# A change to a kernel

A Trainium2 kernel in raw Bass. Each change is traced through the code before it is run; then its result is given, and at the end why.

## The inputs

From the reference program:

~~~python
D_MODEL = 1024
BATCH = 1
SEQ = 512
DEPTH = 1
DEC_BATCH = 8
DEC_SEQ = 1
PAST_LEN = 4096
PAGE_SIZE = 128
RET_HEADS = 4
RET_DK = 128
RET_DV = 128
RET_WIDTH = RET_HEADS * RET_DV
SSD_HEADS = 8
SSD_HEAD_DIM = 64
SSD_WIDTH = SSD_HEADS * SSD_HEAD_DIM
SSD_GROUPS = 2
SSD_STATE = 128
CONV_WIDTH = 4
CONV_CH = SSD_WIDTH + 2 * SSD_GROUPS * SSD_STATE
MIX_WIDTH = RET_WIDTH + SSD_WIDTH
CHUNK = 128
MEM_TOKENS = 256
X_HEADS = 4
X_HEAD_DIM = D_MODEL // X_HEADS
D_FF = 2816
ROPE_BASE = 10000.0
EPS = 1e-6
Q_END = RET_HEADS * RET_DK
K_END = Q_END + RET_HEADS * RET_DK
V_END = K_END + RET_WIDTH
G_END = V_END + RET_WIDTH
Z_END = G_END + SSD_WIDTH
XBC_END = Z_END + CONV_CH
IN_PROJ_WIDTH = XBC_END + SSD_HEADS
kernel_name = 'hymba_retnet_ssd_macaron_memxattn_step'
~~~

The reference program's inputs, by name, type and shape:

~~~text
x_prompt: float32 [1, 512, 1024]
x_sample: float32 [8, 1, 1024]
mem_prompt: float32 [1, 256, 1024]
state_ret: float32 [1, 8, 4, 128, 128]
state_ssm: float32 [1, 8, 8, 64, 128]
state_conv: float32 [1, 8, 3, 1024]
cache_mem_k: float32 [1, 8, 256, 4, 256]
cache_mem_v: float32 [1, 8, 256, 4, 256]
ffn1_norm: float32 [1, 1024]
ffn1_w1: float32 [1, 1024, 2816]
ffn1_w3: float32 [1, 1024, 2816]
ffn1_w2: float32 [1, 2816, 1024]
mix_norm: float32 [1, 1024]
w_in: float32 [1, 1024, 3592]
ret_gn_gain: float32 [1, 512]
conv_w: float32 [1, 4, 1024]
conv_b: float32 [1, 1024]
dt_bias: float32 [1, 8]
A_log: float32 [1, 8]
D_skip: float32 [1, 8]
ssd_norm: float32 [1, 512]
w_out: float32 [1, 1024, 1024]
x_norm: float32 [1, 1024]
mem_norm: float32 [1, 1024]
w_xq: float32 [1, 1024, 1024]
w_xk: float32 [1, 1024, 1024]
w_xv: float32 [1, 1024, 1024]
w_xo: float32 [1, 1024, 1024]
ffn2_norm: float32 [1, 1024]
ffn2_w1: float32 [1, 1024, 2816]
ffn2_w3: float32 [1, 1024, 2816]
ffn2_w2: float32 [1, 2816, 1024]
final_norm: float32 [1024]
~~~

## The kernel

This version passes the check below. Parts that the changes do not touch are left out, as marked.

~~~python
from contextlib import ExitStack
import numpy as np
import concourse.bass as bass
from concourse import mybir
F32 = mybir.dt.float32
F32R = mybir.dt.float32r
ALU = mybir.AluOpType
ACT = mybir.ActivationFunctionType
AX_X = mybir.AxisListType.X
P = 128
D = 1024
DT = D // P
SEQ = 512
NS = 8
T = NS + SEQ
# ... lines 16 to 24 left out
CH = 128
NCH = SEQ // CH
MEM = 256
MT = MEM // P
XH = 4
# ... lines 30 to 58 left out
NORM_LIST = [("ffn1", 8, T), ("mix", 8, T), ("mem", 8, MEM), ("ssd", 5, T), ("x", 8, T), ("ffn2", 8, T),
# ... lines 60 to 87 left out
def tables():
    half = 64
    inv = (10000.0 ** (-np.arange(half) / half)).astype(np.float32)
    pos = np.concatenate([np.full(NS, 4096.0), np.arange(SEQ)]).astype(np.float32)
    ang = (inv[:, None] * pos[None, :]).astype(np.float32)
# ... lines 93 to 114 left out
def build(nc, A):
    ctx = ExitStack()
    with ctx:
# ... lines 118 to 167 left out
        q_t, att_p, oa_lo = region("q", HT4, [("q_t", [P, HR, T])], [("att_p", [P, 2, XH * MEM])],
# ... lines 169 to 173 left out
        g_t, ret_lo, pick_q_hi, qr_hi, att_0 = region("g", HT4, [("g_t", [P, HR, T])],
# ... lines 175 to 177 left out
                                                             [("att_0", [P, XH, SEQ])])
        z_t, ssd_lo, att_1 = region("z", HT4, [("z_t", [P, 4, T])], [("ssd_lo", [P, 4, T])],
                                    [("att_1", [P, XH, SEQ])])
        ret_s, c_ret, mem_t, mem_k, ob_lo = region("h", HT4,
                                            [("ret_s", [P, 2, HR * P]), ("c_ret", [P, 2 * HR * CH + HR])],
                                            [("mem_t", [P, 8, MEM])], [("mem_k", [P, 8, MEM])],
                                            [("ob_lo", [P, 4, T])])
        (v_t, ret_w, ret_k, ret_qd, rope, conv_in,
# ... lines 186 to 188 left out
         cache, s_rows, s_stat, y_out) = region("scratch", 6528,
                         [("v_t", [P, NCH, HR * P]), ("ret_w", [P, HR * CH]), ("ret_k", [P, HR * P]),
# ... lines 191 to 198 left out
                         [("cache", [P, 3, 2048]), ("s_rows", [NS * XH, MEM]), ("s_stat", [NS * XH, 4])],
# ... lines 200 to 215 left out
        decay = sb("decay", [P, 2, NCH * HS], F32, mix)
        att_s = sb("att_s", [P, 2, 3 * XH], F32, mix)
# ... lines 218 to 228 left out
        def m_tile(t, k):
            return flat(t)[:, k * MEM:(k + 1) * MEM]
# ... lines 231 to 235 left out
        pick_h = flat(x_hi)[0:LOW + HR, DT * MEM:DT * MEM + HR * P].rearrange("p (h c) -> p h c", h=HR)
        inv_parts = flat(x_lo)[0:LOW + HR, DT * MEM:DT * MEM + T]
        inv_hi, inv_lo = inv_parts[0:HR, :], inv_parts[LOW:LOW + HR, :]
        pick_r = flat(x_hi)[0:LOW + NS * XH, 0:NS * XH * P].rearrange("p (r c) -> p r c", r=NS * XH)
        sr = flat(x_lo)[0:LOW + NS * XH, 0:MEM]
# ... lines 241 to 362 left out
        def row_tiles(w):
            if w == MEM:
                return [(t * P, P, t * P) for t in range(MT)]
            return [(NS + c * CH, CH, c * CH) for c in range(NCH)] + [(0, NS, SEQ)]
# ... lines 367 to 381 left out
        def norm_diag_dve(name):
            root, inv, n = row_parts(name)
            r = NORM_AT[name]
            nc.vector.wait_ge(row_std_done, r + 1)
            nc.vector.reciprocal(inv, root).then_inc(row_inv_done, 1)
            nc.vector.wait_ge(row_inv_done, r + 1)
            nc.vector.tensor_tensor(diag[:, 0:n, :], ident.unsqueeze(1).to_broadcast([P, n, P]),
                                    inv.unsqueeze(2).to_broadcast([P, n, P]),
# ... lines 390 to 559 left out
        def v4(ap, n=HR):
            return ap.rearrange("p (h c) -> p h c", h=n)
# ... lines 562 to 591 left out
        def token_cols(t):
            return chunk(t) if t < NCH else slice(0, P)
# ... lines 594 to 617 left out
        def v_act():
# ... lines 619 to 626 left out
            for t in range(NCH):
# ... lines 628 to 631 left out
            for r in (0, 2 * LOW):
                ins = nc.scalar.activation(vs[r:r + NS, :], bank(4, rows=NS), ACT.Copy,
                                           scale=row_std[0:NS, 1, NCH:NCH + 1])
# ... lines 635 to 639 left out
        def v_dve():
# ... lines 641 to 646 left out
            do(nc.vector.tensor_tensor(heads(dt_x), heads(bank(5, NDT)),
                                       row_parts("mix")[1].unsqueeze(2).to_broadcast([P, TOKT, HS]), ALU.mult))
            do(nc.vector.tensor_tensor(heads(dt_x), heads(dt_x),
                                       dt_bias.unsqueeze(1).to_broadcast([P, TOKT, HS]), ALU.add))
# ... lines 651 to 653 left out
            nc.vector.scalar_tensor_tensor(out=vs[LOW:LOW + NS, :], in0=bank(4, rows=NS),
                                           scalar=row_std[0:NS, 1, NCH:NCH + 1], in1=f32(vs[0:NS, :]), op0=ALU.mult,
# ... lines 656 to 669 left out
            nc.vector.scalar_tensor_tensor(out=heads(a_dt), in0=heads(dt_r), scalar=-1.0,
                                           in1=a_exp[:, :].unsqueeze(1).to_broadcast([P, TOKT, HS]),
# ... lines 672 to 698 left out
        def ret_a_dve(c):
# ... lines 700 to 703 left out
            nc.vector.tensor_tensor(v4(ret_k[:, :]), v4(bank(5)),
                                    c_ret[:, RET_TABLES:RET_TABLES + HR].unsqueeze(2).to_broadcast([P, HR, P]),
                                    ALU.mult)
            nc.vector.tensor_tensor(v4(ret_qd[:, :]), q_t[:, :, chunk(c)], v4(c_ret[:, HR * CH:2 * HR * CH]),
# ... lines 708 to 719 left out
        def ret_b_act(c):
            nc.scalar.wait_ge(ret_b, c + 1)
            nc.scalar.activation(q_t[:, :, chunk(c)], v4(bank(6)), ACT.Copy).then_inc(ret_y, 1)
# ... lines 723 to 771 left out
        def conv_s_dve():
            do = own_v.do
            taps = xf[:, 0, 0:TAPS * 8 * NS]
            total = xf[:, 1, 0:8 * NS]
            do(nc.vector.tensor_tensor(taps.rearrange("p (x b) -> p x b", b=NS),
                                       conv_s[:, :, :].rearrange("p t (n b) -> p (t n) b", b=NS),
                                       small[:, 0:TAPS * 8].unsqueeze(2).to_broadcast([P, TAPS * 8, NS]), ALU.mult))
            do(nc.vector.tensor_reduce(total, taps.rearrange("p (t x) -> p x t", t=TAPS), AX_X, ALU.add))
            nc.vector.tensor_tensor(total.rearrange("p (n b) -> p n b", b=NS),
                                    total.rearrange("p (n b) -> p n b", b=NS),
                                    conv_b.unsqueeze(2).to_broadcast([P, 8, NS]), ALU.add).then_inc(conv_s_sum, 1)
# ... lines 783 to 789 left out
        def cum_pe():
            nc.tensor.wait_ge(dt_done, 1)
            nc.tensor.wait_ge(ret_w_done, NCH)
            nc.tensor.matmul(bank(4, NCH * HS), upper, a_dt[:, 0:NCH * HS], start=True, stop=True)
            nc.tensor.matmul(bank(4, NCH * HS, NCH * HS), ones, a_dt[:, 0:NCH * HS],
                             start=True, stop=True).then_inc(cum_raw, 1)
        def cum_dve():
            n = NCH * HS
# ... lines 798 to 802 left out
        def cum_act():
            nc.scalar.wait_ge(cum_diff, 1)
            nc.scalar.activation(decay[:, :, :], decay[:, :, :], ACT.Exp).then_inc(decay_done, 1)
            nc.scalar.activation(dt_e[0:NS, 0:HS], a_dt[0:NS, NCH * HS:TOKT * HS], ACT.Exp).then_inc(a_s_exp, 1)
        def ssd_a_pe(c):
            if c == 0:
                nc.tensor.wait_ge(xc_done, 8)
                nc.tensor.wait_ge(cum_diff, 1)
                nc.tensor.wait_ge(ret_y, NCH)
                nc.tensor.wait_ge(ret_s_done, NCH)
# ... lines 813 to 845 left out
        def ssd_a_dve(c):
# ... lines 847 to 850 left out
            nc.vector.tensor_tensor(v4(xdt[:, :], HS), v4(bank(4), HS),
                                    dt_r[:, heads].unsqueeze(2).to_broadcast([P, HS, HP]),
# ... lines 853 to 861 left out
            for g in range(SG):
                w = v4(ssd_l[:, g * 4 * CH:(g + 1) * 4 * CH], 4)
                ins = nc.vector.tensor_tensor(w, bank(5, CH, (SG + g) * CH).unsqueeze(1).to_broadcast([P, 4, CH]), w,
# ... lines 865 to 886 left out
        def ssd_pool(c):
            heads = slice(c * HS, (c + 1) * HS)
            nc.gpsimd.wait_ge(ea_done, c + 1)
            for g in range(SG):
                e = v4(ssd_e[:, g * 4 * CH:(g + 1) * 4 * CH], 4)
                ins = nc.gpsimd.tensor_tensor(e, e, cb[:, SG + g, chunk(c)].unsqueeze(1).to_broadcast([P, 4, CH]),
# ... lines 893 to 897 left out
            nc.gpsimd.tensor_tensor(v4(xdd[:, :], HS), v4(xdt[:, :], HS),
                                    decay[:, 0, heads].unsqueeze(2).to_broadcast([P, HS, HP]),
                                    ALU.mult).then_inc(xdd_done, 1)
            if c:
                nc.gpsimd.wait_ge(ssd_s_done, c)
                nc.gpsimd.tensor_tensor(v4(ssd_sd[:, :], HS), v4(ssd_s[:, :], HS),
                                        decay[:, 1, heads].unsqueeze(2).to_broadcast([P, HS, HP]),
                                        ALU.mult).then_inc(ssd_sd_done, 1)
            if c + 1 < NCH:
                au_pool(c + 1)
        def au_pool(c):
            if c == 0:
                nc.gpsimd.wait_ge(dt_done, 1)
                nc.gpsimd.wait_ge(ret_b, NCH)
            else:
                nc.gpsimd.wait_ge(ssd_a, c)
            nc.gpsimd.tensor_tensor(v4(ssd_au[:, :], HS), upper.unsqueeze(1).to_broadcast([P, HS, CH]),
                                    a_dt[:, c * HS:(c + 1) * HS].unsqueeze(2).to_broadcast([P, HS, CH]),
# ... lines 916 to 990 left out
        def smp_rows_pe():
            nc.tensor.wait_ge(ssd_y, NCH)
            nc.tensor.wait_ge(ssd_s_done, NCH)
# ... lines 994 to 1000 left out
        def decb_pe():
            nc.tensor.wait_ge(dm_done, 1)
            nc.tensor.wait_ge(lmat_raw, NCH)
# ... lines 1004 to 1016 left out
        def smp_rows_dve():
            nc.vector.wait_ge(smp_rows, 1)
            nc.vector.tensor_tensor(v4(y_rows, HS), v4(bank(5, rows=NS), HS),
                                    dt_r[0:NS, NCH * HS:TOKT * HS].unsqueeze(2).to_broadcast([NS, HS, HP]),
# ... lines 1021 to 1068 left out
        def masks_dve():
# ... lines 1070 to 1072 left out
            column = own_column.rearrange("p (a b) -> p a b", a=NS).unsqueeze(1)
            for out, source, n in ((q_mask, q_t[:, :, 0:NS], HR), (c_mask, cb[:, SG:2 * SG, 0:NS], SG)):
                ins = nc.vector.tensor_tensor(out.rearrange("p (h a b) -> p h a b", h=n, a=NS),
                                              source.unsqueeze(3).to_broadcast([P, n, NS, NS]),
                                              column.to_broadcast([P, n, NS, NS]), ALU.mult)
# ... lines 1078 to 1092 left out
        def rs_r_act():
            nc.scalar.wait_ge(y_back, 1)
            nc.scalar.wait_ge(masks_done, 1)
            nc.scalar.activation(q_t[:, :, 0:NS], v4(bank(6, HR * NS)), ACT.Copy).then_inc(rs_r, 1)
# ... lines 1097 to 1103 left out
        def spread_ones(out, rows, n):
            return nc.gpsimd.tensor_tensor(out, fold[0:rows, 0:n].unsqueeze(2).to_broadcast([rows, n, P]),
                                           ones[0:rows, :].unsqueeze(1).to_broadcast([rows, n, P]), ALU.mult)
        def smp_pool():
            def block(p):
# ... lines 1109 to 1115 left out
                nc.gpsimd.tensor_tensor(blocks_hi[:, p % 2, :].rearrange("p (b c) -> p b c", b=n),
                                        f32(source).unsqueeze(1).to_broadcast([R3, n, w]),
                                        own.unsqueeze(2).to_broadcast([R3, n, w]), ALU.mult).then_inc(block_done, 1)
# ... lines 1119 to 1131 left out
            def decay(p):
# ... lines 1133 to 1137 left out
                nc.gpsimd.tensor_tensor(piece, piece,
                                        decb[:, :].rearrange("p (b h) -> p b h", b=NS)[:, 4 * q:4 * q + 4,
                                                                                       4 * g:4 * g + 4]
                                        .unsqueeze(3).to_broadcast([P, 4, 4, HP]), ALU.mult).then_inc(state_decayed, 1)
            nc.gpsimd.wait_ge(vs_done, 1)
            nc.gpsimd.wait_ge(ssd_b, NCH)
            nc.gpsimd.wait_ge(a_s_exp, 1)
            nc.gpsimd.tensor_tensor(dm[:, :].rearrange("p (b h) -> p b h", b=NS),
                                    dt_e[0:NS, 0:HS].unsqueeze(1).to_broadcast([NS, NS, HS]),
                                    eye_s.unsqueeze(2).to_broadcast([NS, NS, HS]), ALU.mult).then_inc(dm_done, 1)
# ... lines 1148 to 1152 left out
            nc.gpsimd.wait_ge(ssd_s_done, NCH)
# ... lines 1154 to 1185 left out
        def gn_s_act():
            nc.scalar.wait_ge(gn_centred, HR + 1)
            nc.scalar.activation(q_t[:, :, 0:NS], v4(bank(6, HR * NS)), ACT.Copy)
            nc.scalar.activation(gn_s[:, :, 0:NS], v4(bank(6, HR * NS)), ACT.Square).then_inc(gn_squared, 1)
# ... lines 1190 to 1249 left out
        def gated_dve(n):
            if n == 0:
                nc.vector.wait_ge(gates_done, 8)
                nc.vector.wait_ge(ssd_y, NCH)
# ... lines 1254 to 1258 left out
        def gated_square_act(n):
# ... lines 1260 to 1263 left out
            else:
                ins = nc.scalar.activation(v4(sq[:, 0, 0:4 * NS]), cx[:, :, 0:NS], ACT.Square)
# ... lines 1266 to 1346 left out
        def xkv_pe():
# ... lines 1348 to 1352 left out
            gemm(W_XK, mem_tiles, x_lo_done, SPLIT0["mem"], width=MEM, after=after)
# ... lines 1354 to 1386 left out
        def xkv_dve():
# ... lines 1388 to 1390 left out
            ssd_b_dve(NCH - 1)
            nc.vector.wait_ge(rstd_done, NORM_AT["mem"] + 1)
            steps = slots("dve")
            for j in range(16):
                st = W_XK if j < 8 else W_XV
                ahead(unit_lo, st, (j % 8) // RING, j % RING)
                if j < 8:
                    nc.vector.wait_ge(unit_done, W_XK.u0 + j + 1)
                    nc.vector.wait_ge(x_lo_done, SPLIT0["mem"] + 8)
                    nc.vector.tensor_tensor(mem_k[:, j, :], bank(2 * (j % 2), MEM), rstd[:, 0:MEM],
# ... lines 1401 to 1424 left out
        inv_done = sem("inv_done")
        pr_done = sem("pr_done")
# ... lines 1427 to 1448 left out
        NROW = NS * XH
# ... lines 1450 to 1457 left out
        def q_rows_act(i):
# ... lines 1459 to 1463 left out
            nc.scalar.activation(qr_hi[0:NS, :], bank(4, MEM, rows=NS), ACT.Copy).then_inc(qr_hi_done, 1)
        def q_rows_dve(i):
            nc.vector.wait_ge(qr_hi_done, i + 1)
            nc.vector.tensor_tensor(qr_hi[LOW:LOW + NS, :], bank(4, MEM, rows=NS), f32(qr_hi[0:NS, :]),
                                    ALU.subtract).then_inc(qr_lo_done, 1)
        def q_spread_pe(i):
# ... lines 1470 to 1472 left out
            for b in range(NS):
                if i and b == 4:
                    nc.tensor.wait_ge(cache_used, 2 * i)
                out = ps[:, 4 * BANK + b * MEM:4 * BANK + (b + 1) * MEM]
                mm = nc.tensor.matmul(out, pick_q_hi[:, b, :], qr_hi[:, :], start=True, stop=True)
                if b % 4 == 3:
                    mm.then_inc(qb_done, 1)
        def s_scores_dve(i):
            for n in (2 * i, 2 * i + 1):
                nc.vector.wait_ge(cache_loaded[n % 3], 16 * (n // 3 + 1))
                nc.vector.wait_ge(qb_done, n + 1)
                for q in range(4):
                    b = 4 * (n % 2) + q
                    for m in range(MT):
                        keys, at = cache[:, n % 3, (q * MT + m) * MEM:(q * MT + m + 1) * MEM], m * NROW + b * XH + i
                        query = ps[:, 4 * BANK + b * MEM:4 * BANK + (b + 1) * MEM]
                        ins = nc.vector.tensor_tensor_reduce(keys, keys, query, 1.0, 0.0,
                                                             ALU.mult, ALU.add, att_c[:, 0, at:at + 1])
                ins.then_inc(cache_used, 1)
        def xq_pe():
            def after(j):
                if j >= 2:
                    (q_spread_pe if j % 2 else q_rows_pe)(j // 2 - 1)
            gemm(W_XQ, x_tiles, x_lo_done, SPLIT0["x"], after=after, norm="x")
        def xq_act():
            for j in range(8):
                ahead(unit_hi, W_XQ, j // RING, j % RING)
                if j >= 2 and j % 2 == 0:
                    q_rows_act(j // 2 - 1)
        def xq_dve():
            for j in range(8):
                nc.vector.wait_ge(unit_done, W_XQ.u0 + j + 1)
                nc.vector.tensor_tensor(two(qx(j)), tile_halves(2 * (j % 2)), two(rstd[:, :]),
                                        ALU.mult).then_inc(pair_free[j % 2], 1)
                ahead(unit_lo, W_XQ, j // RING, j % RING)
                if j >= 2:
                    (s_scores_dve if j % 2 else q_rows_dve)(j // 2 - 1)
        def picks_pool():
            nc.gpsimd.wait_ge(unit_done, W_OUT.u0 + 8)
            nc.gpsimd.memset(f32(qr_hi[:, :]), 0.0).then_inc(picks_made, 1)
            spread_ones(pick_q_hi[:, :, :], LOW + NS, NS).then_inc(picks_made, 1)
        def pick_rows_pool():
            nc.gpsimd.wait_ge(unit_done, W_XQ.u0 + 8)
            spread_ones(pick_r, LOW + NROW, NROW).then_inc(picks_made, 1)
        def score_pe(c):
            b = 2 * (c % 2)
            if c < 2:
                nc.tensor.wait_ge(pair_free[c], W_XO.freed)
            else:
                nc.tensor.wait_ge(ex_done, c - 1)
            if c == 0:
                nc.tensor.wait_ge(pair_free[1], W_XO.freed)
            for i in range(XH):
                out = ps[:, b * BANK + i * MEM:b * BANK + (i + 1) * MEM]
                for d in range(2):
                    mm = nc.tensor.matmul(out, qx(2 * i + d)[:, chunk(c)], mem_k[:, 2 * i + d, :],
                                          start=d == 0, stop=d == 1)
            mm.then_inc(sc_done, 1)
        def att_stats(c):
            return (att_s[:, c % 2, i * XH:(i + 1) * XH] for i in range(3))
        def softmax_dve(c):
            mx, total, inv = att_stats(c)
            b = 2 * (c % 2)
            nc.vector.wait_ge(sc_done, c + 1)
            own_v.do(nc.vector.tensor_reduce(mx, ps[:, b * BANK:(b + 2) * BANK].rearrange("p (i m) -> p i m", i=XH),
                                             AX_X, ALU.max))
            nc.vector.tensor_scalar(mx, mx, -X_SCALE, None, ALU.mult).then_inc(mx_done, 1)
        def softmax_act(c):
            mx, total, inv = att_stats(c)
            b = 2 * (c % 2)
            nc.scalar.wait_ge(mx_done, c + 1)
            if c >= 2:
                nc.scalar.wait_ge(pt_done, c - 1)
            for i in range(XH):
                ins = nc.scalar.activation(att_p[:, c % 2, i * MEM:(i + 1) * MEM],
                                           ps[:, b * BANK + i * MEM:b * BANK + (i + 1) * MEM], ACT.Exp,
                                           bias=mx[:, i:i + 1], scale=X_SCALE, accum_out=total[:, i:i + 1])
            ins.then_inc(ex_done, 1)
        def probs_dve(c):
            mx, total, inv = att_stats(c)
            nc.vector.wait_ge(ex_done, c + 1)
            nc.vector.reciprocal(inv, total).then_inc(inv_done, 1)
        def probs_act(c):
            mx, total, inv = att_stats(c)
            nc.scalar.wait_ge(inv_done, c + 1)
            for i in range(XH):
# ... lines 1559 to 1564 stand in the diff
                nc.tensor.wait_ge(cache_used, NS - 1)
            else:
                nc.tensor.wait_ge(at_done, c)
            for i in range(XH):
                for m in range(MT):
                    mm = nc.tensor.transpose(bank(4 + m, P, i * P), att_p[:, c % 2, i * MEM + m * P:i * MEM + (m + 1) * P],
                                             ident)
            mm.then_inc(pt_done, 1)
        def turned_act(c):
            nc.scalar.wait_ge(pt_done, c + 1)
            if c == 0:
                nc.scalar.wait_ge(qb_done, NS)
            for m, att in enumerate((att_0, att_1)):
                ins = nc.scalar.activation(att[:, :, c * CH:(c + 1) * CH], v4(bank(4 + m)), ACT.Copy)
            ins.then_inc(at_done, 1)
        O_BANKS = (0, 1, 4, 5)
        def o_pe(n):
            i, b = n // 2, O_BANKS[n % 4]
            if n == 0:
                nc.tensor.wait_ge(at_done, NCH)
            if n >= 4:
                nc.tensor.wait_ge(o_lo, n - 3)
            for m, att in enumerate((att_0, att_1)):
                mm = nc.tensor.matmul(bank(b), mem_v[:, m, n * P:(n + 1) * P], att[:, i, :],
                                      start=m == 0, stop=m == 1)
            mm.then_inc(o_done, 1)
        def o_act(n):
            nc.scalar.wait_ge(o_done, n + 1)
            nc.scalar.activation(o_tiles(n)[0][:, NS:T], bank(O_BANKS[n % 4]), ACT.Copy).then_inc(o_hi, 1)
        def o_dve(n):
            nc.vector.wait_ge(o_hi, n + 1)
            hi, lo = o_tiles(n)
            nc.vector.tensor_tensor(lo[:, NS:T], bank(O_BANKS[n % 4]), f32(hi[:, NS:T]), ALU.subtract).then_inc(o_lo, 1)
        def cache_pool():
            picks_pool()
            for i in range(3):
                nc.gpsimd.wait_ge(state_stored[i], 16 * len(range(i, PIECES, 3)))
            for n in range(2 * NS):
                if n >= 3:
# ... lines 1604 to 1609 stand in the diff
            for m in range(MT):
                mm = nc.tensor.transpose(bank(6, P, m * P, rows=NROW), att_c[:, 0, m * NROW:(m + 1) * NROW], ident)
            mm.then_inc(srow_done, 1)
        def s_max_dve():
            nc.vector.wait_ge(srow_done, 1)
            own_v.do(nc.vector.tensor_reduce(s_stat[:, 0:1], bank(6, MEM, rows=NROW), AX_X, ALU.max))
            nc.vector.tensor_scalar(s_stat[:, 0:1], s_stat[:, 0:1], -X_SCALE, None, ALU.mult).then_inc(smx_done, 1)
        def s_exp_act():
            nc.scalar.wait_ge(smx_done, 1)
            nc.scalar.activation(s_rows[:, :], bank(6, MEM, rows=NROW), ACT.Exp, bias=s_stat[:, 0:1], scale=X_SCALE,
                                 accum_out=s_stat[:, 1:2]).then_inc(sex_done, 1)
        def s_probs_dve():
            nc.vector.wait_ge(sex_done, 1)
            own_v.do(nc.vector.reciprocal(s_stat[:, 2:3], s_stat[:, 1:2]))
            nc.vector.tensor_scalar(s_rows[:, :], s_rows[:, :], s_stat[:, 2:3], None, ALU.mult).then_inc(spr_done, 1)
        def s_probs_act():
            nc.scalar.wait_ge(spr_done, 1)
            nc.scalar.wait_ge(unit_done, W_XQ.u0 + 8)
            nc.scalar.activation(sr[0:NROW, :], s_rows[:, :], ACT.Copy).then_inc(sr_hi_done, 1)
        def s_lo_dve():
            nc.vector.wait_ge(sr_hi_done, 1)
            nc.vector.tensor_tensor(sr[LOW:LOW + NROW, :], s_rows[:, :], f32(sr[0:NROW, :]), ALU.subtract).then_inc(sr_lo_done, 1)
        def s_spread_pe(b):
            if b == 0:
                nc.tensor.wait_ge(sr_lo_done, 1)
                nc.tensor.wait_ge(picks_made, 3)
            elif b == 1:
                nc.tensor.wait_ge(ex_done, NCH)
            else:
                nc.tensor.wait_ge(cache_used, NS + b - 1)
            for i in range(XH):
                at = (6 - 4 * (b % 2)) * BANK + i * MEM
                mm = nc.tensor.matmul(ps[:, at:at + MEM], pick_r[:, b * XH + i, :], sr, start=True, stop=True)
            mm.then_inc(ab_done, 1)
        def s_values_dve(b):
            n = NS + b
            nc.vector.wait_ge(cache_loaded[n % 3], 16 * (n // 3 + 1))
            nc.vector.wait_ge(ab_done, b + 1)
            for t in range(DT):
                values, at = cache[:, n % 3, t * MEM:(t + 1) * MEM], (6 - 4 * (b % 2)) * BANK + (t // 2) * MEM
                ins = nc.vector.tensor_tensor_reduce(values, values, ps[:, at:at + MEM], 1.0, 0.0, ALU.mult, ALU.add,
                                                     att_c[:, 1, t * NS + b:t * NS + b + 1])
            ins.then_inc(cache_used, 1)
        def so_act():
            nc.scalar.wait_ge(cache_used, 2 * NS)
            for a, hi in enumerate((oa_hi, ob_hi)):
                ins = nc.scalar.activation(hi[:, :, 0:NS], v4(att_c[:, 1, a * 4 * NS:(a + 1) * 4 * NS]), ACT.Copy)
            ins.then_inc(so_hi, 1)
        def so_dve():
            nc.vector.wait_ge(so_hi, 1)
            for a, (hi, lo) in enumerate(((oa_hi, oa_lo), (ob_hi, ob_lo))):
                ins = nc.vector.tensor_tensor(lo[:, :, 0:NS], v4(att_c[:, 1, a * 4 * NS:(a + 1) * 4 * NS]),
                                              f32(hi[:, :, 0:NS]), ALU.subtract)
            ins.then_inc(so_lo, 1)
        def att_pe():
            score_pe(0)
            q_rows_pe(XH - 1)
            score_pe(1)
            q_spread_pe(XH - 1)
            score_pe(2)
            s_softmax_pe()
            turn_pe(0)
            score_pe(3)
            turn_pe(1)
            s_spread_pe(0)
            turn_pe(2)
            s_spread_pe(1)
            turn_pe(3)
            for n in range(8):
                if n < 6:
                    s_spread_pe(n + 2)
                o_pe(n)
            nc.tensor.wait_ge(so_lo, 1)
        def att_act():
            softmax_act(0)
            q_rows_act(XH - 1)
            probs_act(0)
# ... lines 1687 to 1700 stand in the diff
            so_act()
            o_act(7)
        def att_dve():
            softmax_dve(0)
            q_rows_dve(XH - 1)
            probs_dve(0)
            softmax_dve(1)
            s_scores_dve(XH - 1)
            softmax_dve(2)
            s_max_dve()
            probs_dve(1)
            s_probs_dve()
            s_lo_dve()
            softmax_dve(3)
            probs_dve(2)
            s_values_dve(0)
            probs_dve(3)
            s_values_dve(1)
            for b in range(2, NS):
                s_values_dve(b)
                o_dve(b - 2)
            o_dve(NS - 2)
            so_dve()
            o_dve(NS - 1)
        def final_dve():
            norm_diag_dve("final")
            nc.vector.wait_ge(rstd_done, NORM_AT["final"] + 1)
            nc.vector.wait_ge(unit_done, UNITS)
            for k in range(DT):
                nc.vector.scalar_tensor_tensor(out=y_out[:, k, :], in0=h[:, k, :], scalar=gain("final", k),
                                               in1=rstd[:, :], op0=ALU.mult, op1=ALU.mult).then_inc(xf_done, 1)
        block = ctx.enter_context(nc.Block())
        def load_unit(v, j, src, cols, first=False):
            if not first:
                nc.sync.wait_ge(w_lo, v - RAW + 1)
            nc.sync.dma_start(w_raw[j % RAW][:, 0:cols], src).then_inc(w_loaded[j % RAW], 16)
        @block.sync
        def _(sp):
            sp.dma_start(gains[:, :], A["gains"]).then_inc(gains_loaded, 16)
            for name, st in STAGES.items():
                src = A["w_" + name]
                head = RAW if st.u0 == 0 else 0
                for n in range(head):
                    load_unit(n, n, src[n], st.cols, first=True)
                    if n == 0:
                        for q in range(4):
                            sp.dma_start(h[:, 2 * q:2 * q + 2, :], A["xT"][:, 2 * q:2 * q + 2, :]).then_inc(h_loaded[q], 16)
                    else:
                        sp.dma_start(square[:, :], A["c_square"]).then_inc(square_loaded, 16)
                with sp.Fori(head // 2, st.units // 2) as i:
                    for j in range(2):
                        load_unit(i * 2 + (st.u0 + j), (st.u0 + j) % 2,
                                  src[bass.ds(i * 2 + j, 1)].rearrange("o p c -> (o p) c"), st.cols)
            r = NORM_AT["final"]
            for k in range(0, DT, 2):
                sp.wait_ge(xf_done, MADE0["final"] + k + 2)
                sp.dma_start(A["o_y"][:, k:k + 2, :], y_out[:, k:k + 2, :]).then_inc(y_stored, 16)
            sp.wait_ge(y_stored, 16 * (DT // 2))
        @block.scalar
        def _(act):
            act.sem_inc(pair_free[0], 1)
            act.sem_inc(pair_free[1], 1)
            split_first(0)
            act.wait_ge(gains_loaded, 16)
            for n in range(DT):
                if n % 2 == 0:
                    act.wait_ge(h_loaded[n // 2], 16)
                gained_hi("ffn1", n, h[:, n, :], x_hi[:, n, :])
                norm_square("ffn1", n, h[:, n, :])
                if n in (3, 7):
                    split_first(1 + n // 4)
            act.wait_ge(square_loaded, 16)
            ffn_act("up1", "down1", "ffn1", "mix", 0)
            norm_of_h_act("mix")
            qk_act()
            v_act()
            xbc_act()
            gz_act()
            xkv_act()
            residual_act(W_OUT, "x")
# ... lines 1781 to 1828 left out
        def _(pool):
# ... lines 1830 to 1838 left out
            pool.wait_ge(ret_s_done, NCH)
            pool.dma_start(A["o_ret_p"], ret_s[:, (NCH - 1) % 2, :]).then_inc(ret_stored, 16)
# ... lines 1841 to 1843 left out
            for c in range(NCH):
# ... lines 1845 to 1865 left out
def lay_out(i):
# ... lines 1867 to 1895 left out
    keys = i["cache_mem_k"][0].reshape(2, 4, MT, P, XH, D // XH).transpose(4, 0, 3, 1, 2, 5).reshape(2 * XH, P, -1)
    values = i["cache_mem_v"][0].reshape(NS, MEM, DT, P).transpose(0, 3, 2, 1).reshape(NS, P, DT * MEM)
    a["cache"] = cat([keys, values], 0)
    return a
OUTS = {"o_y": (P, DT, T), "o_ret_p": (P, HR * P), "o_ssm_p": (P, HS * HP), "o_conv_p": (P, 8, TAPS - 1),
        "o_conv_s": (P, TAPS - 1, 8 * NS), "o_ret_s": (HR, P, NS * P), "o_ssm_s": (SG, P, NS * 4 * HP),
        "o_mem_k": (P, DT, MEM), "o_mem_v": (P, MT, D)}
def give(r):
    y = r["o_y"].transpose(2, 1, 0).reshape(T, D)
    return (y[NS:].reshape(1, SEQ, D), y[:NS].reshape(NS, 1, D),
# ... lines 1906 to 1908 left out
            r["o_mem_k"].transpose(2, 1, 0).reshape(1, 1, MEM, XH, D // XH),
            r["o_mem_v"].transpose(1, 0, 2).reshape(1, 1, MEM, XH, D // XH),
# ... lines 1911 to 1925 left out
~~~

## The check

Each version is built for the chip and then run in the instruction-level simulator with its race detector on. The run must end, and the outputs must be finite and agree with the reference within bounds. A version can fail by a data race, a semaphore race, a deadlock, NaN or inf, wrong values, a read of memory that it has not written, or a refusal by the build. The simulator fills memory that was never written with NaN and refuses most reads of bytes that still belong to an earlier tile.

## Change 1, to the kernel above

~~~diff
--- before.py
+++ after.py
@@ -1559,6 +1559,11 @@
                 p = att_p[:, c % 2, i * MEM:(i + 1) * MEM]
                 ins = nc.scalar.activation(p, p, ACT.Copy, scale=inv[:, i:i + 1])
             ins.then_inc(pr_done, 1)
+        def probs_pool(c):
+            mx, total, inv = att_stats(c)
+            nc.gpsimd.wait_ge(inv_done, c + 1)
+            p = v4(att_p[:, c % 2, :])
+            nc.gpsimd.tensor_tensor(p, p, inv.unsqueeze(2).to_broadcast([P, XH, MEM]), ALU.mult).then_inc(pr_done, 1)
         def turn_pe(c):
             nc.tensor.wait_ge(pr_done, c + 1)
             if c == 0:
@@ -1604,6 +1609,9 @@
                     nc.gpsimd.wait_ge(cache_used, n - 2)
                 if n == NS:
                     pick_rows_pool()
+                if n == NS + 3:
+                    for c in range(1, NCH):
+                        probs_pool(c)
                 nc.gpsimd.dma_start(cache[:, n % 3, :], A["cache"][n]).then_inc(cache_loaded[n % 3], 16)
         def s_softmax_pe():
             nc.tensor.wait_ge(cache_used, NS)
@@ -1687,14 +1695,11 @@
             softmax_act(1)
             s_exp_act()
             turned_act(0)
-            probs_act(1)
             s_probs_act()
             softmax_act(2)
             turned_act(1)
-            probs_act(2)
             softmax_act(3)
             turned_act(2)
-            probs_act(3)
             turned_act(3)
             for n in range(7):
                 o_act(n)
~~~

### Trace

1. The hunks.
- Hunk 1 adds `probs_pool(c)`: GpSimd waits `inv_done >= c + 1`, multiplies `att_p[:, c % 2, :]` in place by a broadcast of `inv` (from `att_s`), and increments `pr_done` by 1.
- Hunk 2 calls `probs_pool(1)`, `(2)`, `(3)` in `cache_pool` at n = NS + 3 = 11, after the `cache_used` wait and before the DMA of piece 11.
- Hunk 3 removes `probs_act(1)`, `(2)`, `(3)` from `att_act`. `probs_act(0)` stays.

2. Operands. `att_p` is [P, 2, 1024]; `v4` with n = HR gives [128, HR, 1024/HR]. The constant HR is left out, but `v4(bank(4 + m))` already feeds `att[:, :, chunk]` of shape [P, XH, 128], and the reference has four heads of both kinds. So p is [128, 4, 256], matching `[P, XH, MEM]`. `att_s` comes from `sb(..., F32, mix)`. The activations write `att_p` and the transposes read it as their input, which places it in SBUF. GpSimd touches no PSUM. The dtype that `region` gives is left out.

3. Is there a cycle through the Pool queue? At n = 11 Pool has issued the DMAs for n = 0..10 and waits `cache_used >= 9`. `s_scores_dve` makes counts 1..8 and `s_values_dve(b)` makes count 9 + b. Count 9 is therefore `s_values_dve(0)`.
- DVE order before it includes `softmax_dve(3)` and `probs_dve(2)`. `softmax_dve(3)` needs `sc_done >= 4`, from `score_pe(3)`, which follows `turn_pe(0)` and needs `ex_done >= 2`. Both are reachable: `pr_done` = 1 still comes from ACT.
- `probs_dve(2)` needs `ex_done >= 3`. `softmax_act(2)` waits `pt_done >= 1`, met by `turn_pe(0)`. That is reachable too.
- `s_values_dve(0)` waits `nc.vector.wait_ge(ab_done, b + 1)`, so `ab_done >= 1`, made only by `s_spread_pe(0)`.
- In `att_pe` the order is `score_pe(3)`, `turn_pe(1)`, `s_spread_pe(0)`. `turn_pe(1)` opens with `nc.tensor.wait_ge(pr_done, c + 1)`, so `pr_done >= 2`.
- `pr_done` = 2 now comes only from `probs_pool(1)`, which stands behind `nc.gpsimd.wait_ge(cache_used, n - 2)` with n = 11.

The cycle closes: Pool waits `cache_used >= 9`, DVE waits `ab_done >= 1`, PE waits `pr_done >= 2`, and Pool owes that increment.

4. Could the count of `cache_used` be off by one, so that 9 arrives earlier? `s_scores_dve(i)` increments once for each n in (2i, 2i + 1). `xq_dve` calls it at j = 3, 5, 7 for i = 0, 1, 2, and `att_dve` calls it for i = 3: eight increments. The constant in `s_softmax_pe`, `wait_ge(cache_used, NS)`, agrees with 8, and `so_act` waits 2·NS = 16 = 8 + 8. At n = 10 Pool waits for 8 and passes. At n = 11 it waits for 9 and stops with the semaphore at 8.

5. Does another increment of `pr_done` release PE? The printed incrementers are `probs_act` and `probs_pool`. The ACT list after the change shows `probs_act(0)` only. The semaphore stays at 1.

6. State at the stall. PE stands in `turn_pe(1)`. ACT finishes `softmax_act(2)` and stands in `turned_act(1)` on `pt_done >= 2`. DVE stands in `s_values_dve(0)`; its `cache_loaded[2] >= 48` wait is met by the DMA for n = 8. Pool stands before `probs_pool(1)`. No new instruction ever executes.

7. Does a removed wait open a race before the stall? Each `probs_act(c)` took its `inv_done >= c + 1` wait with it.
- `probs_act(1)` stood before `s_probs_act` and `softmax_act(2)`. Those write `sr`, `att_p` slot 0 and `total` of slot 0. `pt_done >= 1` orders slot 0 after `probs_act(0)`, and so after the reciprocal of chunk 0. That closes.
- `probs_dve(2)` overwrites `inv` slot 0, read by `probs_act(0)`. `ex_done >= 3` follows `pt_done >= 1`, which follows `pr_done >= 1`, so the write is ordered.
- `softmax_dve(3)` writes `mx` slot 1 after `score_pe(3)` waited `ex_done >= 2`; it leaves `inv` slot 1 alone.
- `softmax_act(3)` waits `pt_done >= 2` and is never reached.

8. Semaphore `pr_done` now has two incrementing engines. `probs_pool(1)` waits `inv_done >= 2` and `cache_used >= 9`. The second of these lies behind `turn_pe(0)` through `score_pe(3)` and `softmax_dve(3)`, so the wait for 1 can only be met by ACT's increment. No ambiguity arises.

9. Weighing. The new operands are legal on the printed lines, and no race appears before the stall. The cycle of step 3 holds on every schedule, since it depends only on program order within PE, DVE and Pool and on fixed counts. The version should deadlock, with PE at `turn_pe(1)`, DVE at `s_values_dve(0)` and Pool at the `cache_used >= 9` wait.

Verdict before the run: it deadlocks (chance of passing: 2 in 100).

### Result

The version deadlocked.

~~~text
DeadlockException: Deadlock detected!
simulate(): machine quiescent with 19 timeline(s) still parked — deadlock:
  core 0 I-1146: parked on SemWait { wait: SyncWait { sync_type: semaphore, id: 220, ant_name: Some("pt_done"), wait_mode: sem_ge_imm, wait_value: Some(2), wait_reg: None }, receive_overhead_ns: 8 }
  core 0 I-2563: parked on SemWait { wait: SyncWait { sync_type: semaphore, id: 240, ant_name: Some("ab_done"), wait_mode: sem_ge_imm, wait_value: Some(1), wait_reg: None }, receive_overhead_ns: 7 }
  core 0 I-6660: parked on SemWait { wait: SyncWait { sync_type: semaphore, id: 219, ant_name: Some("pr_done"), wait_mode: sem_ge_imm, wait_value: Some(2), wait_reg: None }, receive_overhead_ns: 12 }
  core 0 I-7942: parked on SemWait { wait: SyncWait { sync_type: semaphore, id: 228, ant_name: Some("cache_used"), wait_mode: sem_ge_imm, wait_value: Some(9), wait_reg: None }, receive_overhead_ns: 8 }
[cut]
~~~

## Trying a fix

Step 3 found this cycle: `pr_done` parked on 2 is `turn_pe(1)`, `ab_done` on 1 is `s_values_dve(0)`, and `cache_used` on 9 is Pool at n = 11, before `probs_pool(1)`. The message is cut. Pool must normalise the three chunks before that wait.

~~~diff
--- before.py
+++ after.py
@@ -1606,11 +1606,11 @@
                 nc.gpsimd.wait_ge(state_stored[i], 16 * len(range(i, PIECES, 3)))
             for n in range(2 * NS):
+                if n == NS + 3:
+                    for c in range(1, NCH):
+                        probs_pool(c)
                 if n >= 3:
                     nc.gpsimd.wait_ge(cache_used, n - 2)
                 if n == NS:
                     pick_rows_pool()
-                if n == NS + 3:
-                    for c in range(1, NCH):
-                        probs_pool(c)
                 nc.gpsimd.dma_start(cache[:, n % 3, :], A["cache"][n]).then_inc(cache_loaded[n % 3], 16)
         def s_softmax_pe():
~~~

`inv_done` reaches 4 with pieces 0 to 10 alone: `probs_dve(3)` follows only `s_values_dve(0)`, which reads piece 8. So no cycle remains. `probs_pool(1)` loses its order after `cache_used >= 9`, but `inv_done >= 2` follows `ex_done >= 2`, and so ACT's earlier `pr_done` increment. Slots of `att_p` and `inv` are reused only behind `pt_done`. The left-out dtype of `att_p` is the main remaining risk. Chance of passing: 88 in 100.

The patched version passed the check.

The run confirms that the deadlock is gone and that the operands pass; it was not run on a chip. The patch cures the fault, adds no wait, and keeps the move to GpSimd. "Pool must normalise the three chunks" is too strong: count 9 needs `pr_done >= 2`, so moving `probs_pool(1)` alone would break the cycle. "follows only `s_values_dve(0)`" omits `probs_dve(3)`'s own wait for `ex_done >= 4`.

## Why change 1 failed

The code alone decides the case: a wait holds everything behind it in its engine's program, so an increment must not stand behind a wait that depends on it. The passing kernel had the same waits in `cache_pool`, `att_pe` and `att_dve`, but `probs_act(1)` raised `pr_done` on ScalarE's queue, outside them.

A chip would hang too (not run): the Trainium skill, "Debugging Trainium Hangs", names unsatisfiable semaphore waits as a cause of hangs.

The trace in hindsight. Step 3 decided it, and step 4 confirmed the count of eight increments from `s_scores_dve`. All four printed waits match steps 3 and 6. Step 2 rested on left-out lines for `HR` and the dtype of `att_p`; the failing run reached the simulator, so the build accepted those operands, and the patched version passes with the same `probs_pool`. The trace named no second fault, and the run of the patched version showed none.

To carry over. When work that increments a semaphore moves into another engine's program in raw Bass, list the waits that stand before it on that queue. Follow each back through the program order of the other engines to see whether it depends on the moved increment.
